# A change to a kernel

A Trainium2 kernel in raw Bass. Each change is traced through the code before it is run; then its result is given, and at the end why.

## The inputs

From the reference program:

~~~python
D_MODEL = 1024
BATCH = 1
SEQ = 512
DEPTH = 2
RET_HEADS = 4
RET_QK_DIM = D_MODEL // RET_HEADS
RET_V_DIM = 2 * RET_QK_DIM
RET_QK_W = RET_HEADS * RET_QK_DIM
RET_V_W = RET_HEADS * RET_V_DIM
RET_CHUNK = 128
ROPE_BASE = 10000.0
SB_HEADS = 16
SB_DIM = 64
SB_W = SB_HEADS * SB_DIM
SB_BLOCK = 128
D_FF = 4 * D_MODEL
N_MOD = 6
EPS = 1e-6
GN_EPS = 1e-5
IN_SPLITS = (RET_QK_W, RET_QK_W, RET_V_W, RET_V_W, SB_W, SB_W, SB_W, D_MODEL, D_MODEL)
IN_W = sum(IN_SPLITS)
kernel_name = "hybrid_retention_stickbreaking_gated_block"
_drawn_inputs = setup_inputs
def setup_inputs(seed: int = 0) -> dict:
    key = jax.random.key(seed)
    ks = jax.random.split(key, 16)
    f32 = jnp.float32
    def w(k, shape, fan_in):
        return jax.random.normal(k, shape, f32) * (fan_in ** -0.5)
    def gain(k, shape):
        return 1.0 + 0.02 * jax.random.normal(k, shape, f32)
    return {
        "x": jax.random.normal(ks[0], (BATCH, SEQ, D_MODEL), f32),
        "c": jax.random.normal(ks[1], (BATCH, D_MODEL), f32),
        "norm_mix_g": gain(ks[2], (DEPTH, D_MODEL)),
        "w_in": w(ks[3], (DEPTH, D_MODEL, IN_W), D_MODEL),
        "w_ret_out": w(ks[4], (DEPTH, RET_V_W, D_MODEL), RET_V_W),
        "w_sb_out": w(ks[5], (DEPTH, SB_W, D_MODEL), SB_W),
        "w_mix_out": w(ks[6], (DEPTH, D_MODEL, D_MODEL), D_MODEL),
        "norm_mlp_g": gain(ks[7], (DEPTH, D_MODEL)),
        "w_up": w(ks[8], (DEPTH, D_MODEL, D_FF), D_MODEL),
        "w_down": w(ks[9], (DEPTH, D_FF, D_MODEL), D_FF),
        "w_ada": w(ks[10], (DEPTH, D_MODEL, N_MOD * D_MODEL), D_MODEL),
        "b_ada": 0.02 * jax.random.normal(ks[11], (DEPTH, N_MOD * D_MODEL), f32),
        "final_g": gain(ks[12], (D_MODEL,)),
    }
def setup_inputs(seed=0):
    import zlib
    import numpy as np
    out = dict(_drawn_inputs(seed))
    spreads = {}
    factors = {'norm_mix_g': 3.283, 'norm_mlp_g': 2.876, 'final_g': 2.878}
    for name, (base, spread) in spreads.items():
        noise = np.random.default_rng([zlib.crc32(name.encode()), seed]).standard_normal(out[name].shape)
        drawn = base * np.exp(spread * noise) if base else spread * noise
        out[name] = __import__('jax').numpy.asarray(drawn.astype(out[name].dtype))
    for name, factor in factors.items():
        out[name] = (out[name] * factor).astype(out[name].dtype)
    return out
~~~

## The kernel

This version passes the check below. Parts that the changes do not touch are left out, as marked.

~~~python
import math
from contextlib import ExitStack, contextmanager
import numpy as np
import concourse.bass as bass
from concourse import mybir
P = 128
D = 1024
SEQ = 512
DEPTH = 2
KT = D // P
TB = SEQ // P
UNIT = 256
IN_W = 11264
RET_HEADS, RET_QK, RET_V = 4, 256, 512
SB_HEADS, SB_DIM = 16, 64
SB_GROUPS = SB_HEADS * SB_DIM // UNIT
D_FF = 4096
QUARTERS = D_FF // D
MODS = 6
SHIFT1, SCALE1, GATE1, SHIFT2, SCALE2, GATE2 = range(MODS)
EPS, GN_EPS = 1e-6, 1e-5
RQ, RK, RV, RG = 0, 1024, 2048, 4096
SQ, SK, SV, GA, GB = 6144, 7168, 8192, 9216, 10240
RET_LOOPS = RET_HEADS // 2
RET_PAIRS = 8
SB_FIRST = RET_LOOPS * RET_PAIRS * 2
SB_LOOP = SB_FIRST + 3
SB_LAST = SB_LOOP + 4 * (SB_GROUPS - 1)
GB_LAST = SB_LAST + 4
SB_OUT = GB_LAST + 1
MIX = SB_OUT + 4
MLP = MIX + 4
LAYER_UNITS = MLP + 8 * QUARTERS
LAYER_PAIRS = LAYER_UNITS // 2
UNITS = DEPTH * LAYER_UNITS
ADA_FIRST = 2 * D // UNIT
FIRST_ON_PE = list(range(1, ADA_FIRST, 3))
FIRST_ON_DVE = [n for n in range(ADA_FIRST) if n not in FIRST_ON_PE]
ADA_UNITS = MODS * D // UNIT
ADA_BATCH = 4
ADA_LOOP = 3 * ADA_BATCH
assert ADA_LOOP * RET_LOOPS == ADA_UNITS and ADA_FIRST == 2 * ADA_BATCH
ADA_CREDIT = 2
ADA_STEPS = ADA_UNITS + ADA_CREDIT
LO_CREDIT = 4
OFF = [0, 512, 1024, 896]
WID = [SEQ - P * j for j in range(TB)]
CAUSAL = sum(WID)
BY_TILE = (1, 1, 1, 1, 1, 3)
BIG = 3.0e38
class Chain:
    def __init__(self, eng, sem):
        self.eng, self.sem, self.base, self.count = eng, sem, 0, 0
    def mark(self, ins):
        ins.then_inc(self.sem, 1)
        self.count += 1
    def settle(self):
        self.eng.wait_ge(self.sem, self.base + self.count)
    def link(self, ins):
        self.mark(ins)
        self.settle()
    @contextmanager
    def loop(self, times, per):
        base, before = self.base, self.count
        with self.eng.Fori(0, times) as i:
            self.base, self.count = base + before + per * i, 0
            yield i
            assert self.count == per, f"the loop marks {self.count} times, not {per}"
        self.base, self.count = base, before + per * times
def hybrid_trunk(nc, x, c, norm_mix_g, w_in, w_ret_out, w_sb_out, w_mix_out, norm_mlp_g,
                 w_up, w_down, w_ada, b_ada, final_g, rope, decay, out):
    f32, f32r = mybir.dt.float32, mybir.dt.float32r
    ALU, ACT = mybir.AluOpType, mybir.ActivationFunctionType
    ds = bass.ds
    EXP_LN = "natural_log_exp_and_others"
    ctx = ExitStack()
    with ctx:
        def sb(name, shape, dt=f32):
            return ctx.enter_context(nc.sbuf_tensor(name, shape, dt))
        def sem(name):
            return ctx.enter_context(nc.semaphore(name))
        x_T = sb("x_T", [P, KT, SEQ])
        h_hi = sb("h_hi", [P, KT, SEQ], f32r)
        h_lo = sb("h_lo", [P, KT, SEQ], f32r)
        y_hi = sb("y_hi", [P, KT, SEQ], f32r)
        y_lo = sb("y_lo", [P, KT, SEQ], f32r)
        ya = sb("ya", [P, KT, SEQ])
        w_raw = sb("w_raw", [P, 2, KT, UNIT])
        w_hi = sb("w_hi", [P, 4, KT, P], f32r)
        w_lo = sb("w_lo", [P, 4, KT, P], f32r)
        slab_base = nc.sbuf_base
        slab = sb("slab", [P, 4 * CAUSAL])
        sp_hi = nc.alloc_sbuf_tensor_at("sp_hi", [P, 2, CAUSAL], f32r, offset=slab_base)
        sp_lo = nc.alloc_sbuf_tensor_at("sp_lo", [P, 2, CAUSAL], f32r, offset=slab_base + 8 * CAUSAL)
        ident = sb("ident", [P, P])
        ones = sb("ones", [P, P])
        upto = sb("upto", [P, P])
        neg_tri = sb("neg_tri", [P, P], f32r)
        neg_ones = sb("neg_ones", [P, P], f32r)
        mod = sb("mod", [P, (DEPTH * MODS + 2) * KT])
        vecs = sb("vecs", [P, 6, KT])
        c_act = sb("c_act", [P, KT])
        one_c = sb("one_c", [P, 1])
        n_scale = sb("n_scale", [P, 2 * DEPTH * KT])
        n_shift = sb("n_shift", [P, 2 * DEPTH * KT])
        eps_c = sb("eps_c", [P, 1])
        gn_eps_c = sb("gn_eps_c", [P, 1])
        WORK = 9216
        work = sb("work", [P, WORK])
        def part(at, *shape):
            n = math.prod(shape)
            assert at + n <= WORK
            v = work[:, at:at + n]
            if len(shape) == 2:
                v = v.rearrange("p (a b) -> p a b", a=shape[0])
            if len(shape) == 3:
                v = v.rearrange("p (a b c) -> p a b c", a=shape[0], b=shape[1])
            return v
        ada_first = part(0, 3, KT, UNIT)
        rows = part(8192, P)
        neg_f = part(8320, P)
        ada_raw = slab[:, 0:2 * KT * UNIT].rearrange("p (s k n) -> p s k n", s=2, k=KT)
        ada_sum = slab[:, 2 * KT * UNIT:(2 * KT + ADA_BATCH) * UNIT].rearrange("p (s n) -> p s n", s=ADA_BATCH)
        x_tok = ya[:, :, :].rearrange("p a b -> p (a b)").rearrange("p (t d) -> p t d", t=TB)
        at_layer = (part(6144, 2, SEQ), part(7168, SEQ), part(7680, SEQ), part(0, 2, SEQ))
        at_mlp = (part(0, 2, SEQ), part(1024, SEQ), part(1536, SEQ), part(2048, 2, SEQ))
        qk = part(0, 4, SEQ)
        v_ret = part(2048, TB, RET_V)
        g_ret = part(4096, TB, SEQ)
        p_ret = part(6144, CAUSAL)
        rope_t = part(7424, 2, SEQ)
        rot = part(8448, SEQ)
        gated_t = rot
        stats = sb("stats", [P, TB, 6])
        moments = sb("moments", [P, TB, 2])
        mean_diff = sb("mean_diff", [P, TB])
        ret_rstd = sb("ret_rstd", [P, TB])
        decay_t = sb("decay_t", [P, SEQ])
        sb_next = part(0, 3, 1024)
        sb_now = part(3072, 3, 1024)
        terms = part(6144, 2, CAUSAL)
        gate_t = part(8704, SEQ)
        sg = part(0, KT, SEQ)
        merged_t = part(4096, 2, SEQ)
        relu_t = part(0, 2, SEQ)
        u_t = part(1024, 2, SEQ)
        y_T = part(3072, KT, SEQ)
        now_k, now_v, now_q = 0, 1, 2
        def tile2(buf, i):
            return buf[:, i, :].rearrange("p (a t) -> p a t", a=2)
        def blocks(buf, i):
            return buf[:, i, :].rearrange("p (s d) -> p s d", s=TB)
        proj = ctx.enter_context(nc.psum_tensor("proj", [P, 2, SEQ], f32))
        att = ctx.enter_context(nc.psum_tensor("att", [P, 6, SEQ], f32))
        att_flat = att[:, :, :].rearrange("p b n -> p (b n)")
        RET_BANKS = [3, 4, 5, 2]
        TURNED_BANKS = [0, 1, 3, 4]
        SB_OUT_BANK = 5
        ADA_BANK = RET_BANKS[2]
        def first_sum(d):
            return ada_sum[:, d % 4, :]
        def scores_of(a):
            return att_flat[:, 3 * a * SEQ:3 * a * SEQ + CAUSAL]
        rows_in, consts_in = sem("rows_in"), sem("consts_in")
        x_in, out_stored = sem("x_in"), sem("out_stored")
        first_in = [sem(f"first_in{s}") for s in range(3)]
        ada_in = [sem("ada_in0"), sem("ada_in1")]
        ada_summed, ada_turned, ada_taken = sem("ada_summed"), sem("ada_turned"), sem("ada_taken")
        first_summed, first_turned = sem("first_summed"), sem("first_turned")
        decay_in, rope_in = sem("decay_in"), sem("rope_in")
        raw_in = [sem("raw_in0"), sem("raw_in1")]
        consts_made, vecs_turned, vecs_ready = sem("consts_made"), sem("vecs_turned"), sem("vecs_ready")
        x_turned, x_ready, x_ready_dve = sem("x_turned"), sem("x_ready"), sem("x_ready_dve")
        c_sig, c_ready, ada_done, mods_ready = sem("c_sig"), sem("c_ready"), sem("ada_done"), sem("mods_ready")
        hi_ready, lo_ready = sem("hi_ready"), sem("lo_ready")
        proj_done = sem("proj_done")
        bank_free = [sem("bank_free0"), sem("bank_free1")]
        squared, sq_used, ms_done, rstd_ready = sem("squared"), sem("sq_used"), sem("ms_done"), sem("rstd_ready")
        x_normed, h_half, h_ready = sem("x_normed"), sem("h_half"), sem("h_ready")
        qk_rotated = sem("qk_rotated")
        scores_done, probs_ready, ret_done = sem("scores_done"), sem("probs_ready"), sem("ret_done")
        moments_ready, ret_rstd_ready, ret_normed = (
            sem("moments_ready"), sem("ret_rstd_ready"), sem("ret_normed"))
        ret_turned, ret_gated, sig_ready = sem("ret_turned"), sem("ret_gated"), sem("sig_ready")
        z_done, log_ready, sp_ready = sem("z_done"), sem("log_ready"), sem("sp_ready")
        broken, weights_exp, weights_ready = sem("broken"), sem("weights_exp"), sem("weights_ready")
        sb_done, sb_half, sb_ready = sem("sb_done"), sem("sb_half"), sem("sb_ready")
        qk_now, v_now = sem("qk_now"), sem("v_now")
        gate_used, merged_sum, merged_half, merged_ready = (
            sem("gate_used"), sem("merged_sum"), sem("merged_half"), sem("merged_ready"))
        u_ready, u_half, u_split = sem("u_ready"), sem("u_half"), sem("u_split")
        y_turned, y_stored, y_stored_dve = (
            sem("y_turned"), sem("y_stored"), sem("y_stored_dve"))
        dve_own, act_own = sem("dve_own"), sem("act_own")
        def tiles(w):
            return w.rearrange("l (k p) n -> p l k n", p=P)
        win_v, wret_v, wsb_v, wmix_v, wup_v, wdown_v, wada_v = map(
            tiles, (w_in, w_ret_out, w_sb_out, w_mix_out, w_up, w_down, w_ada))
        block = ctx.enter_context(nc.Block())
        @block.sync
        def _(sp):
            bias_rows = b_ada.rearrange("l (n p) -> (l n) p", p=P)
            sp.dma_start(rows[0:bias_rows.shape[0], :], bias_rows).then_inc(rows_in, 16)
            sp.dma_start(x_tok, x.rearrange("b (t p) d -> p (b t) d", p=P)).then_inc(x_in, 16)
            for n in range(ADA_FIRST):
                if n - 3 in FIRST_ON_PE:
                    sp.wait_ge(ada_done, FIRST_ON_PE.index(n - 3) + 1)
                elif n >= 3:
                    sp.wait_ge(first_summed, FIRST_ON_DVE.index(n - 3) + 1)
                sp.dma_start(ada_first[:, n % 3:n % 3 + 1, :, :],
                             wada_v[:, 0:1, :, n * UNIT:(n + 1) * UNIT]).then_inc(first_in[n % 3], 16)
            def load_ada(layer, i, k):
                if k < ADA_BATCH:
                    src = wada_v[:, ds(layer, 1), :, ds((ADA_FIRST + k) * UNIT + i * (ADA_LOOP * UNIT), UNIT)]
                else:
                    src = wada_v[:, ds((layer + i) % DEPTH, 1), :, ds((i + 1) % RET_LOOPS * (ADA_LOOP * UNIT) + (k - ADA_BATCH) * UNIT, UNIT)]
                sp.wait_ge(ada_summed, ADA_STEPS * layer + ADA_LOOP * i + k - 1 + ADA_CREDIT)
                sp.dma_start(ada_raw[:, k % 2:k % 2 + 1, :, :], src).then_inc(ada_in[k % 2], 16)
            def load(pair, unit, src):
                s = unit % 2
                sp.wait_ge(lo_ready, 4 * pair + 2 * unit - 2 + LO_CREDIT)
                sp.dma_start(w_raw[:, s:s + 1, :, :], src).then_inc(raw_in[s], 16)
            with sp.Fori(0, DEPTH) as layer:
                l1 = ds(layer, 1)
                first = layer * LAYER_PAIRS
                def w_in_cols(col):
                    return win_v[:, l1, :, ds(col, UNIT)]
                with sp.Fori(0, RET_LOOPS) as i:
                    pair = first + RET_PAIRS * i
                    for j in range(2):
                        head_qk, head_v = (2 * i + j) * RET_QK, (2 * i + j) * RET_V
                        cols = [RQ + head_qk, RK + head_qk, RV + head_v, RV + UNIT + head_v,
                                RG + head_v, RG + UNIT + head_v]
                        for n, col in enumerate(cols):
                            load(pair, 6 * j + n, w_in_cols(col))
                            for k in ([], [], [], [0, 1], [2], [3])[n]:
                                load_ada(layer, i, ADA_BATCH * j + k)
                    for m in range(4):
                        load(pair, 12 + m, wret_v[:, l1, ds(KT * i, KT), m * UNIT:(m + 1) * UNIT])
                        for k in ([], [8, 9], [10], [11])[m]:
                            load_ada(layer, i, k)
                for n, col in enumerate([SK, SV, SQ]):
                    load(first, SB_FIRST + n, win_v[:, l1, :, col:col + UNIT])
                with sp.Fori(0, SB_GROUPS - 1) as g:
                    pair = first + 2 * g
                    for n, col in enumerate([GA - UNIT, SK, SV, SQ]):
                        load(pair, SB_LOOP + n, w_in_cols(g * UNIT + (col + UNIT)))
                for n, col in enumerate([GA + 3 * UNIT] + [GB + m * UNIT for m in range(4)]):
                    load(first, SB_LAST + n, win_v[:, l1, :, col:col + UNIT])
                for m in range(8):
                    load(first, SB_OUT + m, (wsb_v if m < 4 else wmix_v)[:, l1, :, m % 4 * UNIT:(m % 4 + 1) * UNIT])
                def load_quarter(pair, f):
                    for m in range(4):
                        load(pair, MLP + m, wup_v[:, l1, :, ds(f * D + m * UNIT, UNIT)])
                    for m in range(4):
                        load(pair, MLP + 4 + m, wdown_v[:, l1, ds(KT * f, KT), m * UNIT:(m + 1) * UNIT])
                with sp.Fori(0, QUARTERS - 1) as f:
                    load_quarter(first + 4 * f, f)
                load_quarter(first + 4 * (QUARTERS - 1), QUARTERS - 1)
            for t in range(TB):
                sp.wait_ge(y_stored, t + 1)
                sp.wait_ge(y_stored_dve, t + 1)
                sp.dma_start(out[0, t * P:(t + 1) * P, :], x_tok[:, t, :]).then_inc(out_stored, 16)
            sp.wait_ge(out_stored, 16 * TB)
        @block.gpsimd
        def _(pool):
            pool.memset(ident[:, :], 0.0).then_inc(consts_made, 1)
            pool.memset(ones[:, :], 1.0 / D).then_inc(consts_made, 1)
            pool.memset(upto[:, :], BIG).then_inc(consts_made, 1)
            pool.memset(neg_f, -1.0).then_inc(consts_made, 1)
            pool.memset(one_c[:, :], 1.0).then_inc(consts_made, 1)
            pool.wait_ge(consts_made, 5)
            pool.affine_select(out=ident[:, :], in_=ident[:, :], compare_op=ALU.not_equal, fill=1.0,
                               base=0, pattern=[[-1, P]], channel_multiplier=1).then_inc(consts_made, 1)
            pool.affine_select(out=upto[:, :], in_=upto[:, :], compare_op=ALU.is_gt, fill=0.0,
                               base=0, pattern=[[1, P]], channel_multiplier=-1).then_inc(consts_made, 1)
            pool.tensor_copy(neg_ones[:, :], neg_f).then_inc(consts_made, 1)
            pool.wait_ge(consts_made, 8)
            pool.affine_select(out=neg_f, in_=neg_f, compare_op=ALU.is_ge, fill=0.0,
                               base=0, pattern=[[-1, P]], channel_multiplier=1).then_inc(consts_made, 1)
            pool.wait_ge(consts_made, 9)
            pool.tensor_copy(neg_tri[:, :], neg_f).then_inc(consts_made, 1)
            pool.sem_inc(lo_ready, LO_CREDIT)
            with pool.Fori(0, UNITS // 2) as v:
                for s in range(4):
                    pool.wait_ge(hi_ready, 4 * v + s + 1)
                    pool.tensor_tensor(w_lo[:, s, :, :], w_raw[:, s // 2, :, P * (s % 2):P * (s % 2 + 1)],
                                       w_hi[:, s, :, :], ALU.subtract).then_inc(lo_ready, 1)
        @block.scalar
        def _(act):
            own = Chain(act, act_own)
            act.dma_start(decay_t[0:8, 0:P], c.rearrange("b (n p) -> (b n) p", p=P)).then_inc(consts_in, 16)
            act.dma_start(decay_t[8:24, 0:P], norm_mix_g.rearrange("l (n p) -> (l n) p", p=P)).then_inc(consts_in, 16)
            act.dma_start(decay_t[24:40, 0:P], norm_mlp_g.rearrange("l (n p) -> (l n) p", p=P)).then_inc(consts_in, 16)
            act.dma_start(decay_t[40:48, 0:P], final_g.rearrange("(n p) -> n p", p=P)).then_inc(consts_in, 16)
            act.wait_ge(vecs_ready, 1)
            act.activation(c_act[:, :], vecs[:, 0, :], ACT.Sigmoid).then_inc(c_sig, 1)
            act.preload_act_table_set(EXP_LN)
            def square(n, k, buffers):
                if k >= 2:
                    act.wait_ge(sq_used, 7 * n + max(2, k - 1))
                act.activation(buffers[0][:, k % 2, :], x_T[:, k, :], ACT.Square).then_inc(squared, 1)
            for k in range(KT):
                if k % 2:
                    act.wait_ge(x_turned, k + 1)
                    act.activation(x_T[:, k, :], att[:, k % 6, :], ACT.Copy).then_inc(x_ready, 1)
                    act.wait_ge(x_ready, k // 2 + 1)
                else:
                    act.wait_ge(x_ready_dve, k // 2 + 1)
                square(0, k, at_layer)
            def split_weights(pair, unit, j):
                s = unit % 2
                act.wait_ge(raw_in[s], 16 * (pair + unit // 2 + 1))
                act.activation(w_hi[:, 2 * s + j, :, :], w_raw[:, s, :, P * j:P * (j + 1)],
                               ACT.Copy).then_inc(hi_ready, 1)
            def products(pair, unit, j):
                act.wait_ge(proj_done, 4 * pair + 2 * unit + j + 1)
            def norm(n, buffers):
                rstd = buffers[2]
                act.wait_ge(ms_done, n + 1)
                own.link(act.activation(rstd, att[:, 0, :], ACT.Ln, bias=eps_c[:, :]))
                act.activation(rstd, rstd, ACT.Exp, scale=-0.5).then_inc(rstd_ready, 1)
            def norm_affine(n, buffers, between=None):
                norm(n, buffers)
                act.wait_ge(mods_ready, n + 1)
                normed = buffers[3]
                for k in range(KT):
                    act.wait_ge(x_normed, KT * n + k + 1)
                    act.activation(h_hi[:, k, :], normed[:, k % 2, :], ACT.Identity,
                                   bias=n_shift[:, ds(KT * n + k, 1)]).then_inc(h_half, 1)
                    if between and k % 2:
                        between(k // 2)
            def sigmoid(dst, src):
                ins = act.activation(dst, src, ACT.Sigmoid)
                act.preload_act_table_set(EXP_LN)
                return ins
            with own.loop(DEPTH, 38) as layer:
                first = layer * LAYER_PAIRS
                for j in range(2):
                    split_weights(first, 0, j)
                norm_affine(2 * layer, at_layer, lambda j: split_weights(first, 1, j) if j < 2 else None)
                act.dma_start(rope_t, rope).then_inc(rope_in, 16)
                with own.loop(RET_LOOPS, 2) as i:
                    pair = first + RET_PAIRS * i
                    for j in range(2):
                        head = 4 * layer + 2 * i + j
                        u = 6 * j
                        for unit in (u, u + 1):
                            for half in range(2):
                                products(pair, unit, half)
                                if unit == u and half == 0:
                                    act.dma_start(decay_t[:, :], decay[:, ds(2 * i + j, 1), :].rearrange("p a n -> p (a n)")
                                                  ).then_inc(decay_in, 16)
                                split_weights(pair, unit + 2, half)
                        for unit in (u + 2, u + 3):
                            for half in range(2):
# ... lines 357 to 380 left out
                def store_feature(pair, unit, half, dst, scale=1.0):
                    products(pair, unit, half)
                    act.activation(dst, proj[:, half, :], ACT.Copy, scale=scale).then_inc(bank_free[half], 1)
                    split_weights(pair, unit + 2, half)
                def store_k(pair, unit, half):
                    store_feature(pair, unit, half, tile2(sb_next, now_k)[:, half, :])
                def store_q(pair, unit, half):
                    store_feature(pair, unit, half, tile2(sb_next, now_q)[:, half, :], SB_DIM ** -0.5)
                def store_v(pair, unit):
                    for half in range(2):
                        products(pair, unit, half)
                        act.activation(blocks(sb_next, now_v)[:, 2 * half:2 * half + 2, :],
                                       proj[:, half, :].rearrange("p (a n) -> p a n", a=2),
                                       ACT.Copy).then_inc(bank_free[half], 1)
                    for half in range(2):
                        split_weights(pair, unit + 2, half)
                def gate(pair, unit, half, dst, done):
                    products(pair, unit, half)
                    sigmoid(dst, proj[:, half, :]).then_inc(done, 1)
                    split_weights(pair, unit + 2, half)
                def logs(n):
                    for a in range(2):
                        act.wait_ge(z_done, 2 * n + a + 1)
                        own.link(act.activation(terms[:, a, :], scores_of(a), ACT.Abs))
                        own.link(act.activation(terms[:, a, :], terms[:, a, :], ACT.Exp, scale=-1.0))
                        act.activation(terms[:, a, :], terms[:, a, :], ACT.Ln, bias=1.0).then_inc(log_ready, 1)
                def weights(n):
                    for a in range(2):
                        act.wait_ge(broken, 2 * n + a + 1)
                        act.wait_ge(sp_ready, 2 * n + a + 1)
                        act.activation(terms[:, a, :], scores_of(a), ACT.Exp).then_inc(weights_exp, 1)
                def head_pair_out(n, tile):
                    act.wait_ge(sb_done, n + 1)
                    act.activation(y_hi[:, tile, :], att[:, SB_OUT_BANK:SB_OUT_BANK + 1, :], ACT.Copy).then_inc(sb_half, 1)
                for half in range(2):
                    store_k(first, SB_FIRST, half)
# ... lines 417 to 461 left out
                def added(pair, unit, half):
                    act.wait_ge(bank_free[half], 2 * pair + unit + 2)
                for m in range(4):
                    for half in range(2):
                        products(first, MIX + m, half)
                        split_weights(first, MIX + m + 2, half)
                        added(first, MIX + m, half)
                        square(2 * layer + 1, 2 * m + half, at_mlp)
                norm_affine(2 * layer + 1, at_mlp)
                def up(pair, f):
                    for m in range(4):
                        for half in range(2):
                            k = 2 * m + half
                            products(pair, MLP + m, half)
                            act.activation(relu_t[:, half, :], proj[:, half, :], ACT.Relu).then_inc(bank_free[half], 1)
                            act.wait_ge(u_ready, KT * (4 * layer + f) + k + 1)
                            act.activation(y_hi[:, k, :], u_t[:, half, :], ACT.Copy).then_inc(u_half, 1)
                            split_weights(pair, MLP + m + 2, half)
                def down(pair, last):
                    for m in range(4):
                        for half in range(2):
                            products(pair, MLP + 4 + m, half)
                            if not last or m < 2:
                                split_weights(pair, MLP + 4 + m + 2, half)
                            if last:
                                added(pair, MLP + 4 + m, half)
                                square(2 * layer + 2, 2 * m + half, at_layer)
                with own.loop(QUARTERS - 1, 0) as f:
                    up(first + 4 * f, f)
                    down(first + 4 * f, False)
                up(first + 4 * (QUARTERS - 1), QUARTERS - 1)
                down(first + 4 * (QUARTERS - 1), True)
            norm(2 * DEPTH, at_layer)
            for t in range(TB):
                act.wait_ge(y_turned, 2 * t + 2)
                act.activation(x_tok[:, t, SEQ:2 * SEQ], att[:, 2 * (t % 3) + 1, :], ACT.Copy).then_inc(y_stored, 1)
        @block.tensor
        def _(pe):
# ... lines 500 to 502 left out
            pe.wait_ge(consts_in, 64)
            pe.transpose(att[:, 0, 0:n_rows], rows[0:n_rows, :], ident[0:n_rows, 0:n_rows])
            pe.transpose(att[:, 0, n_rows:n_rows + 6 * KT], decay_t[0:6 * KT, 0:P],
                         ident[0:6 * KT, 0:6 * KT]).then_inc(vecs_turned, 1)
            pe.wait_ge(x_in, 16)
            for k in range(KT):
# ... lines 509 to 512 left out
                for t in range(TB):
                    last = pe.transpose(att[:, k % 6, t * P:(t + 1) * P], x_tok[:, t, k * P:(k + 1) * P], ident[:, :])
                last.then_inc(x_turned, 1)
            pe.wait_ge(c_ready, 1)
# ... lines 517 to 531 left out
            def turn_ada(layer, i, batch):
                pe.wait_ge(ada_summed, ADA_STEPS * layer + ADA_LOOP * i + ADA_BATCH * (batch + 1) + ADA_CREDIT)
                for q in range(ADA_BATCH):
                    for j in range(2):
                        at = 2 * q + j
                        last = pe.matmul(att[:, ADA_BANK, at:at + 1], ada_sum[:, q, j * P:(j + 1) * P],
                                         one_c[:, :], start=True, stop=True)
                last.then_inc(ada_turned, 1)
            def half_unit(pair, unit, j, hi, lo, tile_ready=None):
                slot = 2 * (unit % 2) + j
                pe.wait_ge(lo_ready, 4 * pair + 2 * unit + j + 1 + LO_CREDIT)
                pe.wait_ge(bank_free[j], 2 * pair + unit + 1)
                for k in range(KT):
                    if tile_ready:
                        tile_ready(k)
                    for n, (w, a) in enumerate(((w_hi, hi), (w_hi, lo), (w_lo, hi))):
                        last = pe.matmul(proj[:, j, :], w[:, slot, k, :], a[:, k, :],
                                         start=k == 0 and n == 0, stop=k == KT - 1 and n == 2)
                last.then_inc(proj_done, 1)
            def whole_unit(pair, unit, hi, lo, tile_ready=None):
                for j in range(2):
                    half_unit(pair, unit, j, hi, lo, tile_ready if j == 0 else None)
# ... lines 554 to 584 left out
            def mean_square(n, buffers):
                pe.wait_ge(sq_used, 7 * n + 7)
                pe.matmul(att[:, 0, :], ones[:, :], buffers[1], start=True, stop=False)
                pe.wait_ge(squared, KT * n + KT)
                pe.matmul(att[:, 0, :], ones[:, :], buffers[0][:, 1, :], start=False, stop=True).then_inc(ms_done, 1)
            def normed_ready(n):
                return lambda k: pe.wait_ge(h_ready, KT * n + k + 1)
            with pe.Fori(0, DEPTH) as layer:
                first = layer * LAYER_PAIRS
                mean_square(2 * layer, at_layer)
                with pe.Fori(0, RET_LOOPS) as i:
                    pair = first + RET_PAIRS * i
                    for h in range(2):
# ... lines 598 to 617 left out
                        for t in range(TB):
# ... lines 619 to 621 left out
                            for j in range(t + 1):
                                at = OFF[j] + P * (t - j)
                                last = pe.matmul(att[:, RET_BANKS[t], :], p_ret[:, at:at + P], v_ret[:, j, :],
                                                 start=j == 0, stop=j == t)
                            last.then_inc(ret_done, 1)
                        half_unit(pair, u + 5, 0, h_hi, h_lo)
                        pe.wait_ge(ret_normed, 4 * head + TB)
                        for e in range(4):
                            for t in range(TB):
                                last = pe.transpose(att[:, TURNED_BANKS[e], P * t:P * (t + 1)],
                                                    qk[:, t, P * e:P * (e + 1)], ident[:, :])
                            last.then_inc(ret_turned, 1)
                        half_unit(pair, u + 5, 1, h_hi, h_lo)
                    def gated_ready(k):
                        pe.wait_ge(ret_gated, 4 * (4 * layer + 2 * i) + k + 1)
# ... lines 637 to 654 left out
                def break_stick(n):
                    for a in range(2):
                        pe.wait_ge(sp_ready, 2 * n + a + 1)
                        for i in range(TB):
                            for j in range(i, TB):
                                at = 3 * a * SEQ + OFF[i] + P * (j - i)
                                for sp_part in (sp_hi, sp_lo):
                                    last = pe.matmul(att_flat[:, at:at + WID[j]],
                                                     (neg_tri if i == j else neg_ones)[:, :],
                                                     sp_part[:, a, OFF[j]:OFF[j] + WID[j]],
                                                     start=False, stop=True, skip_group_check=True)
                        last.then_inc(broken, 1)
                def outputs(n, tile):
                    pe.wait_ge(weights_ready, 2 * n + 2)
                    for j in range(TB):
                        for a in range(2):
                            col = 2 * SB_DIM * tile + SB_DIM * a
                            last = pe.matmul(att[SB_DIM * a:SB_DIM * (a + 1), SB_OUT_BANK, P * j:SEQ],
                                             blocks(sb_now, now_v)[:, j, col:col + SB_DIM],
                                             terms[:, a, OFF[j]:OFF[j] + WID[j]],
                                             start=j == 0, stop=j == TB - 1, skip_group_check=True)
                    last.then_inc(sb_done, 1)
# ... lines 677 to 702 left out
                for m in range(8):
# ... lines 704 to 706 left out
                    for half in range(2):
                        half_unit(first, unit, half, hi, lo, tile_ready if half == 0 else None)
                mean_square(2 * layer + 1, at_mlp)
                def quarter(pair, f):
                    for m in range(4):
                        if m == 0:
                            first_unit(pair, MLP, h_hi, h_lo, normed_ready(2 * layer + 1), BY_TILE)
                        for half in range(2):
                            if m > 0:
                                half_unit(pair, MLP + m, half, h_hi, h_lo)
                    for m in range(4):
                        for half in range(2):
                            half_unit(pair, MLP + 4 + m, half, y_hi, y_lo,
                                      (lambda k: pe.wait_ge(u_split, KT * (4 * layer + f) + k + 1))
                                      if m == half == 0 else None)
                with pe.Fori(0, QUARTERS - 1) as f:
                    quarter(first + 4 * f, f)
                quarter(first + 4 * (QUARTERS - 1), QUARTERS - 1)
            mean_square(2 * DEPTH, at_layer)
            for t in range(TB):
                for half in range(2):
# ... lines 728 to 730 left out
                    for k in range(4 * half, 4 * half + 4):
                        pe.wait_ge(x_normed, KT * 2 * DEPTH + k + 1)
                        last = pe.transpose(att[:, bank, P * (k % 4):P * (k % 4 + 1)], y_T[:, k, P * t:P * (t + 1)],
                                            ident[:, :])
                    last.then_inc(y_turned, 1)
        @block.vector
        def _(dve):
# ... lines 738 to 746 left out
            dve.wait_ge(vecs_turned, 1)
            own.link(dve.tensor_copy(mod[:, 0:n_rows], att[:, 0, 0:n_rows]))
            dve.tensor_copy(vecs[:, :, :], att[:, 0, n_rows:n_rows + 6 * KT].rearrange("p (a b) -> p a b", a=6)
                            ).then_inc(vecs_ready, 1)
            dve.wait_ge(vecs_ready, 1)
            dve.wait_ge(c_sig, 1)
            dve.tensor_tensor(c_act[:, :], c_act[:, :], vecs[:, 0, :], ALU.mult).then_inc(c_ready, 1)
            def add_square(n, k, buffers):
                if 1 <= k <= KT - 2:
                    dve.wait_ge(squared, KT * n + k + 1)
                    if k >= 2:
                        dve.wait_ge(sq_used, 7 * n + k)
                    sq, sq_sum = buffers[0], buffers[1]
                    dve.tensor_tensor(sq_sum, sq[:, 0, :] if k == 1 else sq_sum, sq[:, k % 2, :],
                                      ALU.add).then_inc(sq_used, 2 if k == 1 else 1)
            def copy_x(k):
                dve.wait_ge(x_turned, k + 1)
                dve.tensor_copy(x_T[:, k, :], att[:, k % 6, :]).then_inc(x_ready_dve, 1)
            def weigh_rows(acc, raw, done):
                own.link(dve.tensor_scalar(acc, raw[:, 0, :], c_act[:, 0:1], None, ALU.mult))
                for k in range(1, KT):
                    ins = dve.scalar_tensor_tensor(acc, raw[:, k, :], c_act[:, k:k + 1], acc, ALU.mult, ALU.add)
                    if k < KT - 1:
                        own.link(ins)
                    else:
                        ins.then_inc(done, 1)
            dve.wait_ge(c_ready, 1)
            for d, n in enumerate(FIRST_ON_DVE):
                for k in ([0], [2], [4, 6], [], [])[d]:
                    copy_x(k)
                for k in ([], [], [1, 2], [3, 4], [5, 6])[d]:
                    add_square(0, k, at_layer)
                dve.wait_ge(first_in[n % 3], 16 * (n // 3 + 1))
                if d >= 4:
# ... lines 781 to 786 left out
            def scale_and_shift(layer, which):
                n = 2 * layer + which
                shift = layer * (MODS * KT) + KT * (SHIFT1, SHIFT2)[which]
                gain = vecs[:, 1 + DEPTH * which:1 + DEPTH * (which + 1), :].rearrange("p a b -> p (a b)")
                own.mark(dve.scalar_tensor_tensor(n_scale[:, ds(KT * n, KT)], mod[:, ds(shift + KT, KT)], 1.0,
                                                  gain[:, ds(layer * KT, KT)], ALU.add, ALU.mult))
                dve.tensor_copy(n_shift[:, ds(KT * n, KT)], mod[:, ds(shift, KT)]).then_inc(mods_ready, 1)
            def sum_ada(layer, i, k):
                dve.wait_ge(ada_in[k % 2], 16 * (ADA_UNITS // 2 * layer + ADA_LOOP // 2 * i + k // 2 + 1))
                weigh_rows(ada_sum[:, k % ADA_BATCH, :], ada_raw[:, k % 2, :, :], ada_summed)
            def take_ada(layer, i, batch):
                dve.wait_ge(ada_turned, 6 * layer + 3 * i + batch + 1)
                at = MODS * KT * layer + 2 * (ADA_FIRST + ADA_BATCH * batch)
                at = ds(at + i * (2 * ADA_LOOP) if batch == 0 else at + i * (MODS * KT - 2 * ADA_LOOP), 2 * ADA_BATCH)
                ins = dve.tensor_tensor(mod[:, at], mod[:, at], att[:, ADA_BANK, 0:2 * ADA_BATCH], ALU.add)
                ins.then_inc(ada_taken, 1)
                dve.wait_ge(ada_taken, 6 * layer + 3 * i + batch + 1)
            def products(pair, unit, half):
                dve.wait_ge(proj_done, 4 * pair + 2 * unit + half + 1)
            def taken(pair, unit, half):
                dve.wait_ge(bank_free[half], 2 * pair + unit + 2)
            def free(ins, half):
                ins.then_inc(bank_free[half], 1)
# ... lines 810 to 824 left out
            def add_to_x(pair, unit, half, k, gate_col):
                products(pair, unit, half)
                free(dve.scalar_tensor_tensor(x_T[:, k, :], proj[:, half, :], mod[:, ds(gate_col + k, 1)],
                                              x_T[:, k, :], ALU.mult, ALU.add), half)
            with own.loop(DEPTH, 302) as layer:
# ... lines 830 to 833 left out
                scale_and_shift(layer, 0)
                norm(2 * layer, at_layer)
                with own.loop(RET_LOOPS, 42 + 7 * ADA_LOOP) as i:
                    pair = first + RET_PAIRS * i
                    for h in range(2):
# ... lines 839 to 861 left out
                        def silu(n):
                            dve.wait_ge(sig_ready, 4 * head + n + 1)
                            free(dve.tensor_tensor(g_ret[:, n, :], g_ret[:, n, :], proj[:, n % 2, :], ALU.mult), n % 2)
                        def moments_of(t):
                            dve.wait_ge(ret_done, 4 * head + t + 1)
                            own.mark(dve.bn_stats(stats[:, t, :], att[:, RET_BANKS[t], :]))
                        silu(0)
                        take_ada(layer, i, h)
# ... lines 870 to 884 left out
                        for t in range(TB):
                            dve.tensor_scalar(qk[:, t, :], att[:, RET_BANKS[t], :], moments[:, t, 0:1],
                                              ret_rstd[:, t:t + 1], ALU.subtract, ALU.mult).then_inc(ret_normed, 1)
                        silu(2)
                        taken(pair, u + 5, 0)
                        for e in range(4):
# ... lines 891 to 893 left out
                            dve.wait_ge(ret_turned, 4 * head + e + 1)
                            own.link(dve.tensor_tensor(gated_t, g_ret[:, e, :], att[:, TURNED_BANKS[e], :], ALU.mult))
                            own.link(dve.tensor_copy(y_hi[:, 4 * h + e, :], gated_t))
                            dve.tensor_tensor(y_lo[:, 4 * h + e, :], gated_t, y_hi[:, 4 * h + e, :],
# ... lines 898 to 907 left out
                def mask(buf):
                    three = buf[:, 0:3 * SEQ - 2 * P].rearrange("p (j n) -> p j n", n=P)[:, 0:9:4, :]
                    dve.tensor_tensor(three, three, upto[:, :].rearrange("p (a n) -> p a n", a=1).to_broadcast([P, 3, P]),
                                      ALU.min)
                    one = buf[:, OFF[3]:OFF[3] + P]
                    return dve.tensor_tensor(one, one, upto[:, :], ALU.min)
                def softplus(n):
                    for a in range(2):
                        dve.wait_ge(log_ready, 2 * n + a + 1)
                        own.link(dve.scalar_tensor_tensor(terms[:, a, :], scores_of(a), 0.0, terms[:, a, :],
                                                          ALU.max, ALU.add))
                        own.link(mask(terms[:, a, :]))
                        own.link(dve.tensor_copy(sp_hi[:, a, :], terms[:, a, :]))
                        dve.tensor_tensor(sp_lo[:, a, :], terms[:, a, :], sp_hi[:, a, :],
                                          ALU.subtract).then_inc(sp_ready, 1)
                def mask_weights(n):
                    for a in range(2):
                        dve.wait_ge(weights_exp, 2 * n + a + 1)
                        mask(terms[:, a, :]).then_inc(weights_ready, 1)
                def low_output(n, tile):
                    dve.wait_ge(sb_half, n + 1)
                    dve.tensor_tensor(y_lo[:, tile, :], att[:, SB_OUT_BANK:SB_OUT_BANK + 1, :], y_hi[:, tile, :],
                                      ALU.subtract).then_inc(sb_ready, 1)
                def take_qk(pair, unit):
                    taken(pair, unit, 1)
                    for part_of in (now_k, now_q):
                        ins = dve.tensor_copy(sb_now[:, part_of, :], sb_next[:, part_of, :])
                    ins.then_inc(qk_now, 1)
                def take_v():
                    dve.tensor_copy(sb_now[:, now_v, :], sb_next[:, now_v, :]).then_inc(v_now, 1)
# ... lines 938 to 959 left out
                for m in range(8):
                    for half in range(2):
# ... lines 962 to 971 left out
                        else:
                            add_square(2 * layer + 1, k - 1, at_mlp)
                            add_to_x(first, SB_OUT + m, half, k, gates + KT * GATE1)
                scale_and_shift(layer, 1)
                norm(2 * layer + 1, at_mlp)
                def quarter(pair, f, last):
                    for m in range(4):
# ... lines 979 to 987 left out
                    for m in range(4):
                        for half in range(2):
                            k = 2 * m + half
                            if last:
                                add_square(2 * layer + 2, k - 1, at_layer)
                            add_to_x(pair, MLP + 4 + m, half, k, gates + KT * GATE2)
                with own.loop(QUARTERS - 1, 0) as f:
# ... lines 995 to 997 left out
            for k in range(KT):
                dve.scalar_tensor_tensor(y_T[:, k, :], x_T[:, k, :], vecs[:, 5, k:k + 1], at_layer[2],
                                         ALU.mult, ALU.mult).then_inc(x_normed, 1)
            for t in range(TB):
                dve.wait_ge(y_turned, 2 * t + 1)
                dve.tensor_copy(x_tok[:, t, 0:SEQ], att[:, 2 * (t % 3), :]).then_inc(y_stored_dve, 1)
def rope_tables():
    half = RET_QK // 2
    inv_freq = np.power(np.float32(10000.0), -np.arange(half, dtype=np.float32) / np.float32(half))
    angle = inv_freq[:, None] * np.arange(SEQ, dtype=np.float32)[None, :]
    return np.stack([np.cos(angle), np.sin(angle)], axis=1).astype(np.float32)
def decay_tables():
    gamma = 1.0 - 2.0 ** (-5.0 - np.arange(RET_HEADS))
    rel = np.arange(SEQ)[None, None, :] - np.arange(P)[:, None, None]
    table = np.where(rel >= 0, gamma[None, :, None] ** np.maximum(rel, 0), 0.0) * RET_QK ** -0.5
    return table.astype(np.float32)
_INS = ["x", "c", "norm_mix_g", "w_in", "w_ret_out", "w_sb_out", "w_mix_out", "norm_mlp_g",
        "w_up", "w_down", "w_ada", "b_ada", "final_g"]
def kernel(**inputs):
# ... lines 1017 to 1022 left out
    args = [nc.dram_tensor(f"in_{name}", a.shape, mybir.dt.from_np(a.dtype), kind="ExternalInput").ap()
            for name, a in arrays.items()]
    out = nc.dram_tensor("out", inputs["x"].shape, mybir.dt.float32, kind="ExternalOutput").ap()
# ... lines 1026 to 1029 left out
~~~

## The check

Each version is built for the chip and then run in the instruction-level simulator with its race detector on. The run must end, and the outputs must be finite and agree with the reference within bounds. A version can fail by a data race, a semaphore race, a deadlock, NaN or inf, wrong values, a read of memory that it has not written, or a refusal by the build. The simulator fills memory that was never written with NaN and refuses most reads of bytes that still belong to an earlier tile.

## Change 1, to the kernel above

~~~diff
--- before.py
+++ after.py
@@ -122,8 +122,6 @@
         ada_raw = slab[:, 0:2 * KT * UNIT].rearrange("p (s k n) -> p s k n", s=2, k=KT)
         ada_sum = slab[:, 2 * KT * UNIT:(2 * KT + ADA_BATCH) * UNIT].rearrange("p (s n) -> p s n", s=ADA_BATCH)
         x_tok = ya[:, :, :].rearrange("p a b -> p (a b)").rearrange("p (t d) -> p t d", t=TB)
-        at_layer = (part(6144, 2, SEQ), part(7168, SEQ), part(7680, SEQ), part(0, 2, SEQ))
-        at_mlp = (part(0, 2, SEQ), part(1024, SEQ), part(1536, SEQ), part(2048, 2, SEQ))
         qk = part(0, 4, SEQ)
         v_ret = part(2048, TB, RET_V)
         g_ret = part(4096, TB, SEQ)
@@ -153,6 +151,8 @@
         proj = ctx.enter_context(nc.psum_tensor("proj", [P, 2, SEQ], f32))
         att = ctx.enter_context(nc.psum_tensor("att", [P, 6, SEQ], f32))
         att_flat = att[:, :, :].rearrange("p b n -> p (b n)")
+        at_layer = (part(6144, 2, SEQ), part(7168, SEQ), att[:, 1, :], att[:, 2:4, :])
+        at_mlp = (part(0, 2, SEQ), part(1024, SEQ), att[:, 1, :], att[:, 2:4, :])
         RET_BANKS = [3, 4, 5, 2]
         TURNED_BANKS = [0, 1, 3, 4]
         SB_OUT_BANK = 5
~~~

### Trace

1. The diff has two hunks.
   - Hunk 1 deletes `at_layer` and `at_mlp` from the `part(...)` list. The `[2]` entries were work columns 7680.. and 1536.., and the `[3]` entries were work 0.. and 2048...
   - Hunk 2 defines both again after `att`. `[0]` and `[1]` keep their SBUF offsets. `[2]` (rstd) becomes `att[:, 1, :]`, PSUM bank 1 of att, and `[3]` (normed) becomes `att[:, 2:4, :]`, banks 2 and 3. No semaphore changes.

2. Names and shapes. Both tuples are used only inside the engine blocks, which are traced later, so moving the definitions hides nothing. `att[:, 1, :]` is [128, 512] fp32, exactly 2 KiB. `att[:, 2:4, :]` is [128, 2, 512], the same shape as `part(0, 2, SEQ)`, and `normed[:, k % 2, :]` selects bank 2 or 3. The indices fit.

3. Are the operands legal? `mean_square` feeds PE only `buffers[1]` and `buffers[0][:, 1, :]`, which stay in SBUF. ACT in `norm` reads bank 0, writes bank 1, then runs Exp in place with fp32 elements. ACT then reads `normed` and writes `h_hi` in SBUF. The Trainium skill's PSUM page allows 4-byte ScalarE and VectorE writes to PSUM, and at most one PSUM tensor input per VectorE instruction. The final y_T instruction has `x_T` in SBUF, a scalar from `vecs`, and rstd in PSUM: one PSUM tensor. The DVE `norm` is left out, so its operands cannot be counted.

4. Does layer norm 0 collide with the x copies? ACT copies k=7 from bank 7 % 6 = 1 and squares it; PE waits `squared` 8 before `ms_done`, and ACT waits `ms_done` 1 before writing bank 1. DVE's k=6 copy uses bank 0. Banks 1 to 3 are clear of x data. The banks of the first ada sums are in omitted lines and remain undecided.

5. Within a norm, ACT's Ln and Exp are separated by `own.link`, and `rstd_ready` follows Exp. Alternating normed tiles would put a DVE write of k=1 in bank 3 beside an ACT read of k=0 in bank 2. The DVE waits guarding reuse are hidden in `norm`, so whether a same-bank overlap exists there is not settled.

6. Does PE touch banks 1 to 3 during an `at_mlp` norm? The visible quarter matmuls, `half_unit`, write only `proj`; `first_unit` is left out. The `take_ada` bank is `RET_BANKS[2]` = 5. `outputs` uses bank 5 too. Nothing visible collides here.

7. The last norm is n = 2 * DEPTH = 4. ACT waits `ms_done` 5, places rstd in bank 1 and raises `rstd_ready`. DVE then runs, for k = 0..7, `dve.scalar_tensor_tensor(y_T[:, k, :], x_T[:, k, :], vecs[:, 5, k:k + 1], at_layer[2], ...)`, raising `x_normed` each time. Every one of the eight reads all 512 columns of bank 1.

8. Which bank does PE fill meanwhile? The assignment of `bank` is omitted, but the consumers fix it: DVE reads `att[:, 2 * (t % 3), :]` after `y_turned` 2t+1, and ACT reads `att[:, 2 * (t % 3) + 1, :]` after 2t+2. For t=0 the halves are therefore banks 0 and 1.

9. Trip t=0, half=0: k=0..3 wait `x_normed` 33..36 and write bank 0. DVE reads bank 1, so these stay apart. Trip t=0, half=1, k=4: PE waits `KT * 2 * DEPTH + k + 1` = 32 + 5 = 37, then transposes into bank 1, columns 0..127. Count 37 is reached when DVE has finished k=4. DVE's k=5, 6 and 7 still have to read bank 1 for `at_layer[2]`.

10. Could another wait close this? The printed loop waits per k, and a wait for 40 ahead of it would make those waits idle. Lines 728 to 730 may guard bank reuse, but for t=0 no consumer of bank 1 has run. Before the change rstd sat in SBUF at work 7680, so nothing needed PE to hold back for k=5..7. PE's write is thus unordered with DVE's k=5 read of the same bytes. The PSUM page adds that two engines on one bank and quadrant at once collide. In the middle trip, k=5 waits 38 and overlaps k=6's read likewise; at k=7 the wait is 40 and all reads are done. For t=1..2 banks 2 to 5 are used, after x_normed 40.

11. Ranking: the visible fault is the bank 1 conflict in the tail, present whenever PE follows the printed waits. Overwritten rstd could also give wrong values in y_T tiles 5..7, but the unordered access comes first. Earlier phases show no visible certain fault, although their hidden waits remain a possibility of an earlier race. The forecast is a data race on att bank 1.

Verdict before the run: it fails with a data race (chance of passing: 4 in 100).

### Result

The version failed with a data race.

~~~text
PsumBankConflict: PSUM bank conflict (core 0): PE WRITE(att) and the earlier DVE READ(att) both use PSUM bank 3, partitions 0-31, and nothing orders them: the earlier instruction is DVE instruction #1495 and engine PE is only synchronized with DVE instructions through #1492.
Prior Instruction I-8321 : DVE TensorScalarPtr out=[dt.float32@work_set+6656:[[9216, 128], [1, 512]]] in=[dt.float32@x_T_set+3584:[[4096, 128], [1, 512]], dt.float32@vecs_set+47:[[48, 128], [1, 1]], dt.float32@att_set+512:[[3072, 128], [1, 512]]] op0=AluOpType.mult reverse0=False op1=AluOpType.mult reverse1=False apply_transpose=False is_tensor_scalar_addr=False is_scalar_tensor_tensor=True is_tensor_tensor_scan=False negate_second_output=False  update:S[x_normed]++1
Current Instruction I-6251 :  PE Matmult wait:S[x_normed]>=37 out=[dt.float32@att_set+512:[[3072, 128], [1, 128]]] in=[dt.float32@ident_set:[[128, 128], [1, 128]], dt.float32@work_set+5120:[[9216, 128], [1, 128]]] start_tensor_calc=True stop_tensor_calc=True is_transpose=True tile_size=(128, 128) tile_position=(0, 0) 
~~~

## Trying a fix

Step 9 found it: the transpose waiting for 37 (`work_set+5120`, k=4) is ordered only through DVE #1492, while #1495 (`x_T_set+3584`, k=7) still reads rstd at `att_set+512`. PSUM bank 3 is att bank 1 behind `proj`. Half 1 must await all eight.

~~~diff
--- before.py
+++ after.py
@@ -730,5 +730,5 @@
                         pe.wait_ge(y_stored if half else y_stored_dve, 1)
                     for k in range(4 * half, 4 * half + 4):
-                        pe.wait_ge(x_normed, KT * 2 * DEPTH + k + 1)
+                        pe.wait_ge(x_normed, KT * 2 * DEPTH + (KT if half else k + 1))
                         last = pe.transpose(att[:, bank, P * (k % 4):P * (k % 4 + 1)], y_T[:, k, P * t:P * (t + 1)],
                                             ident[:, :])
~~~

For half 1 the wait becomes 40, which the eight final DVE instructions reach without anything from PE, so every read of bank 1 ends before its first transpose and no deadlock arises. Half 0 keeps its waits and writes bank 0. The run had already reached the tail, which speaks for the earlier norms. The remaining risk is the guard of reused banks in the left-out lines for t=3, or an output error, and it is small. Chance of passing: 93 in 100.

The patched version passed the check.

The pass confirms that waiting for all eight reads before half 1 cures the fault; the patched version was not run on a chip. The rise to 40 is needed, and the whole change is kept. PE gives up overlapping its k=4..6 transposes at t=0 with DVE's last products. "without anything from PE" is too strong: the tail norm needs `ms_done` 5, which PE raises before this loop. The wait that guards bank reuse, `pe.wait_ge(y_stored if half else y_stored_dve, 1)`, is printed in the patch's context; the condition over it is left out, so for t=3 the pass alone speaks for it.

## Why change 1 failed

The rule is in the Trainium skill's PSUM page: accesses of two engines to one bank and quadrant must be ordered, even at disjoint columns. Before the change rstd was in SBUF at work 7680, outside every bank that PE fills, so a wait per tile was enough. A chip would be exposed too: a collision error and wrong read data, and likely rstd columns overwritten before k=5..7 read them (not run).

The trace in hindsight. The forecast was right. Steps 7 to 10 decided it, and they hold. The bank in step 8 was inferred from the consumers because its assignment is left out; the message confirms it. Steps 4 and 5 left the first ada sums and the waits inside the DVE `norm` open. The patched version keeps rstd in att bank 1 and normed in `att[:, 2:4, :]` and passes, so in the simulator the existing waits suffice there. The overwritten rstd of step 11 is a consequence of the same fault, and the longer wait rules it out.

To carry over. When a vector reused by a loop of reads moves from SBUF to a PSUM bank, check every access that another engine makes to the same bank and quadrant: it must be ordered with those reads. A later write there must come after the last read, not just after the tile that the writer consumes.
